# A change to a kernel

A Trainium2 kernel in raw Bass. Each change is traced through the code before it is run; then its result is given, and at the end why.

## The inputs

From the reference program:

~~~python
D_MODEL = 1024
BATCH = 1
SEQ = 512
DEPTH = 1
HEAD_DIM = 64
N_FOX_HEADS = 8
N_SB_HEADS = 8
FOX_WIDTH = N_FOX_HEADS * HEAD_DIM
SB_WIDTH = N_SB_HEADS * HEAD_DIM
MIX_WIDTH = FOX_WIDTH + SB_WIDTH
IN_COLS = 3 * FOX_WIDTH + 3 * SB_WIDTH + N_FOX_HEADS
Q_BLOCK = 128
N_MEM = 256
N_MEM_HEADS = 4
MEM_HEAD_DIM = D_MODEL // N_MEM_HEADS
D_FF = ((8 * D_MODEL // 3 + 255) // 256) * 256
CONV_WIDTH = 3
EPS = 1e-6
DEPTH_2 = 2
CHUNK = 64
N_A = DEPTH_2 // 2
N_B = DEPTH_2 - N_A
GMLP_BLOCK = 128
GATE_DIM = 2 * D_MODEL
A_GROUPS = 8
A_GROUP_DIM = GATE_DIM // A_GROUPS
B_HEADS = 8
QK_NOPE = 128
QK_ROPE = 64
V_HEAD = 128
Q_LORA = 384
KV_LORA = 256
ROPE_THETA = 10000.0
D_FF_2 = 4 * D_MODEL
_drawn_inputs = setup_inputs
def setup_inputs(seed=0):
    out = dict(first_inputs(seed))
    for name, value in second_inputs(seed + 1).items():
        if name != "x":
            out[name + "_2"] = value
    return out
def setup_inputs(seed=0):
    import zlib
    import numpy as np
    out = dict(_drawn_inputs(seed))
    spreads = {}
    factors = {'fox_out_g': 4.748,
     'sb_out_g': 4.637,
     'xattn_norm_g': 8.0,
     'mem_norm_g': 8.0,
     'ffn_norm_g': 4.35,
     'conv_b': 4.477,
     'a_ln_v_g_2': 4.817,
     'a_ln_v_b_2': 8.0,
     'b_q_norm_g_2': 8.0,
     'kv_src_norm_g_2': 4.44,
     'kv_a_norm_g_2': 3.653}
    for name, (base, spread) in spreads.items():
        noise = np.random.default_rng([zlib.crc32(name.encode()), seed]).standard_normal(out[name].shape)
        drawn = base * np.exp(spread * noise) if base else spread * noise
        out[name] = __import__('jax').numpy.asarray(drawn.astype(out[name].dtype))
    for name, factor in factors.items():
        out[name] = (out[name] * factor).astype(out[name].dtype)
    return out
~~~

## The kernel

This version passes the check below. Parts that the changes do not touch are left out, as marked.

~~~python
from contextlib import ExitStack
import numpy as np
import concourse.bass as bass
from concourse import mybir
F32 = mybir.dt.float32
F32R = mybir.dt.float32r
I32 = mybir.dt.int32
ALU = mybir.AluOpType
ACT = mybir.ActivationFunctionType
AX = mybir.AxisListType
P = 128
S = 512
D = 1024
KT = D // P
TT = S // P
# ... lines 16 to 24 left out
NOPE, ROPE, VH = 128, 64, 128
MLA_HEADS = 8
# ... lines 27 to 30 left out
SLOT = 2048
COLS = 256
PIECES = 2
# ... lines 34 to 52 left out
def weight_stream(w):
# ... lines 54 to 58 left out
    def rows(name, granule):
# ... lines 60 to 117 left out
def build(nc, w, out):
# ... lines 119 to 121 left out
    with ExitStack() as ctx:
        def sb(name, shape, dt=F32):
            return ctx.enter_context(nc.sbuf_tensor(name, shape, dt))
        def sem(name):
            return ctx.enter_context(nc.semaphore(name))
        raw = sb("raw", [P, 2, SLOT])
        w_hi = sb("w_hi", [P, 2, SLOT], F32R)
        w_lo = sb("w_lo", [P, 2, SLOT], F32R)
        x = sb("resid", [P, KT, S])
        h_hi = sb("h_hi", [P, KT, S], F32R)
        h_lo = sb("h_lo", [P, KT, S], F32R)
        g_hi = sb("g_hi", [P, 4, S], F32R)
        g_lo = sb("g_lo", [P, 4, S], F32R)
# ... lines 135 to 137 left out
        rstd = sb("rstd", [P, 2, S])
        rstd_col = sb("rstd_col", [P, 12])
        small = sb("small", [P, 48])
        biases = sb("biases", [P, 4, P])
        arena = sb("arena", [P, 21504])
        def at(start, *shape):
            n = int(np.prod(shape))
            v = arena[:, start:start + n]
            if len(shape) == 2:
                return v.rearrange("p (a b) -> p a b", b=shape[1])
            return v
        x_stage, mem_stage = at(0, TT, D), at(14336, MT, D)
# ... lines 150 to 152 left out
        x_squares, mem_squares = at(4096, TT, D), at(10240, MT, D)
        sq, sq_normed = at(0, KT, S), at(4096, KT, S)
        fox_q, fox_k, fox_v = at(0, 8, S), at(4096, 8, S), at(8192, TT, S)
        sb_k, mixed = at(4096, 4, S), at(10240, TT, S)
        squared, row_stats = at(19456, S), at(19968, 80)
        by_feature_sb, squares_sb, pair_sums, diag_sb = at(10240, 4, S), at(18432, S), at(20048, 256), at(18944, S)
        squares_fox, diag_fox = at(20480, S), at(20992, S)
        mem_k, mem_v, sb_v = at(12288, KT, NMEM), at(6144, MT, D), at(14336, TT, S)
        mem_q = at(0, KT, S)
        prob, prob_t, keep = at(16384, 2, S), at(17408, 2, S), at(18432, 2, S)
        sb_keep, sb_prob = at(8192, 3, S), [at(16384, S), at(16896, S), at(9728, S)]
# ... lines 164 to 170 stand in the diff
        bs_all, ws_t, ws_sum, ws_stage = at(16384, 8, P), at(17408, 8, P), at(18432, 8, P), at(8192, 8, P)
        lat_q, lat_kv, lat_sq, rope_q = at(0, 3, S), at(6656, 2, S), at(4096, 5, S), at(4608, 2, S)
        diag, diag_kv = at(19456, 2, S), at(4096, S)
        mla_q, mla_k, mla_v, mla_qr = at(0, 8, S), at(4096, 8, S), at(8192, TT, 1024), at(12288, 8, S)
# ... lines 175 to 181 stand in the diff
        quarters, second_form, final_gain = at(11264, 2, SLOT), at(15360, 1024), at(16384, 8, P)
        first_form, fourth_form, last_r = [at(4096, 1024), at(17408, 1024)], [at(5120, 1024), at(18432, 1024)], at(19456, 4, S)
        y_squares = [at(17408, S), at(17920, S), at(18432, S), at(18944, S)] + [last_g[:, j, :] for j in range(4)]
        causal = biases.rearrange("p a b -> p (a b)")
        y_sums, y_bias = small[:, 32:40], small[:, 40:44]
        neg_max, row_sum, row_inv = small[:, 0:2], small[:, 2:4], small[:, 4:6]
# ... lines 188 to 213 left out
        consts = sem("consts")
        masks_ready = sem("masks_ready")
        sb_masked = sem("sb_masked")
        group_squared = sem("group_squared")
        group_summed = sem("group_summed")
        mix_full = sem("mix_full")
# ... lines 220 to 225 stand in the diff
        w_split_pool = sem("w_split_pool")
        tile_full = sem("tile_full")
        tile_taken = sem("tile_taken")
        vec_t = sem("vec_t")
        hi_done = sem("hi_done")
        h_ready = sem("h_ready")
# ... lines 232 to 272 left out
        def cols_view(t, slot):
            return t[:, slot, :].rearrange("p (k n) -> p k n", n=COLS)
        def rows_view(t, slot):
            return t[:, slot, :].rearrange("p (k n) -> p k n", k=2)
        def quarter_view(t, slot):
            return t[:, slot, :].rearrange("p (k n) -> p k n", k=4)
        def gain(name, i=0):
            c = COLUMN[name] + i
            return vec[:, c:c + 1]
        UNITS = [(h, i) for h in range(8) for i in range(TT)]
        BLOCKS = [(h, i) for i in range(TT) for h in range(HEADS)]
        KEYS_AT = [s for s in range(16) for _ in range(2)]
        SB_VALUES_AT = range(16, 32)
        MEM_VALUES_AT = [s for s in range(8) for _ in range(2)] + list(range(10, 26))
        TURN_AT = (4, 8)
# ... lines 288 to 298 stand in the diff
        four_prob_t = {"fox": [at(17408, S), at(17920, S), at(18944, S), at(20992, S)],
                       "sb": [at(17408, S), at(17920, S), at(18944, S), rstd[:, 1, :]]}
        def prob_t_of(kind, u):
            return four_prob_t[kind][u % 4] if kind in four_prob_t else prob_t[:, u % 2, :]
        def prob_of(kind, u):
            return {"fox": fox_prob, "sb": sb_prob}.get(kind, late_prob)[u % 3]
        def keys(kind, i):
            return NMEM if kind == "mem" else P * (i + 1)
        CHUNKS, ENDS, LOADS, START = [], [], [], []
        passed, loads = 0, [0, 0]
        stream, NOT_SHARED = weight_stream(w)
        def slot_of(c):
            return (c + (c >= NOT_SHARED)) % 2
        for item in stream:
# ... lines 313 to 317 left out
            if item[0] not in ("tiles", "mlp1"):
                slot = slot_of(len(CHUNKS))
# ... lines 320 to 331 left out
        def by_pool(chunks):
            return sum(SHARED[:chunks])
        def split_piece(c, j):
            size, _, _, used = CHUNKS[c]
# ... lines 336 to 357 left out
        class Blocks:
# ... lines 359 to 385 left out
            def up_loads(self, c):
                slot = self.up_slot(c)
# ... lines 388 to 399 left out
            def wait_place(self, engine, p):
# ... lines 401 to 404 left out
                else:
                    c = MLP_AT[self.m] - 2
                    engine.wait_ge(tile_full, ENDS[c if slot_of(c) == self.place[p] // 2 else c + 1])
# ... lines 408 to 418 left out
        block = ctx.enter_context(nc.Block())
        @block.sync
        def _(sp):
# ... lines 422 to 431 left out
            def load_mlp(m):
# ... lines 433 to 435 left out
                def load_up(c):
                    slot = b.up_slot(c)
                    sp.dma_start(cols_view(raw, slot), up_cols[:, :, COLS * c:COLS * c + COLS]).then_inc(w_loaded[slot], 16)
# ... lines 439 to 461 left out
            def wait_split(c):
                sp.wait_ge(w_split, by_vector(c + 1))
                if SHARED[c]:
                    sp.wait_ge(w_split_pool, by_pool(c + 1))
            for c, (_, _, parts, _) in enumerate(CHUNKS):
# ... lines 467 to 472 left out
                if NOT_SHARED <= c < NOT_SHARED + 2:
                    sp.wait_ge(w_split, MLP[0].lows("up", 2 * LAST + 1 - (c - NOT_SHARED), 1))
                elif c >= 2:
                    wait_split(c - 2)
                slot = slot_of(c)
                for dst, src in parts(raw[:, slot, :]):
                    sp.dma_start(dst, src).then_inc(w_loaded[slot], 16)
            load_mlp(1)
            out_tiles = out.rearrange("(t p) n -> p t n", p=P)
            def store(t, half, block, made, n):
                sp.wait_ge(made, n)
                sp.dma_start(out_tiles[:, t, 512 * half:512 * half + 512], block[:, t % 2, :]).then_inc(stored, 16)
# ... lines 485 to 492 left out
        def _(pool):
# ... lines 494 to 496 left out
            G = nc.gpsimd
# ... lines 498 to 511 left out
            G.memset(fox_q[HD:HD + 1, :, :], 1.0).then_inc(q_filled, 1)
# ... lines 513 to 515 left out
            def sum_of_group(g, total):
                pool.wait_ge(group_squared, g + 1)
                G.tensor_tensor(pair_sums, squared[:, 0:256], squared[:, 256:512], ALU.add).then_inc(group_summed, 1)
                pool.wait_ge(group_summed, 2 * g + 1)
                G.tensor_tensor(total, pair_sums[:, 0:P], pair_sums[:, P:256], ALU.add).then_inc(group_summed, 1)
# ... lines 521 to 525 left out
            G.memset(of_pair[HD:P, 0, :, :], 0.0).then_inc(q_filled, 1)
            G.memset(of_pair[0:HD, 1, :, :], 0.0).then_inc(q_filled, 1)
            pool.wait_ge(q_filled, 3)
            sum_of_group(3, squares_fox[:, 384:512])
            for n, (h, i) in enumerate(BLOCKS):
# ... lines 531 to 534 left out
                for j, (what, fill) in enumerate(((sb_keep[:, (len(BLOCKS) + n) % 3, :], 1.0), (sb_prob[(len(BLOCKS) + n) % 3], 0.0))):
                    block = what[:, P * i:P * i + P]
                    if n or j:
                        pool.wait_ge(sb_masked, 2 * n + j)
                    G.affine_select(out=block, in_=block, compare_op=ALU.is_gt, fill=fill, base=0,
# ... lines 540 to 542 left out
            def chunk_rows(n):
                q = q_rows[64 - 64 * (n // 2):128 - 64 * (n // 2), :]
                k = rope_k[n // 2][64 - 64 * (n // 2):128 - 64 * (n // 2), :]
                rows, fill_from = (q, 0) if n % 2 else (k, P // 2)
                pool.wait_ge(mla_ones, 4)
                G.affine_select(out=rows, in_=rows, compare_op=ALU.is_ge, fill=0.0, base=-fill_from,
                                pattern=[[1, S]], channel_multiplier=-P).then_inc(mla_masked, 1)
                pool.wait_ge(mla_masked, 2 * n + 1)
                G.affine_select(out=rows, in_=rows, compare_op=ALU.is_ge, fill=0.0, base=P // 2 - 1 + fill_from,
                                pattern=[[-1, S]], channel_multiplier=P).then_inc(mla_masked, 1)
# ... lines 553 to 563 stand in the diff
                pool.wait_ge(y_squared, j + 1)
                G.tensor_tensor(y, y, first_half, ALU.mult).then_inc(y_gained, 1)
        @block.tensor
        def _(pe):
            chunk, tile, h_n, g_n, stats = Count(), Count(), Count(), Count(), Count()
            unit, group = Count(), Count()
            def wait_chunk():
                pe.wait_ge(w_split, by_vector(chunk.n + 1))
                if SHARED[chunk.n]:
                    pe.wait_ge(w_split_pool, by_pool(chunk.n + 1))
            def next_bank():
                if tile.n >= 4:
                    pe.wait_ge(tile_taken, tile.n - 3)
                return tile_bank[tile.n % 4]
            def full(last):
                last.then_inc(tile_full, 1)
                tile.n += 1
            def split_sum(dst, stationary, moving, arrive=None, part=None):
                n = len(stationary)
                for k in part or range(n):
                    (a_hi, a_lo), (b_hi, b_lo) = stationary[k], moving[k]
                    if arrive is not None:
                        pe.wait_ge(h_ready, arrive + k + 1)
                    nc.tensor.matmul(dst, a_hi, b_hi, start=(k == 0), stop=False)
                    nc.tensor.matmul(dst, a_hi, b_lo, start=False, stop=False)
                    last = nc.tensor.matmul(dst, a_lo, b_hi, start=False, stop=(k == n - 1))
                return last
            def h_tiles(n=KT, first=0, cut=slice(0, S)):
                return [(h_hi[:, first + k, cut], h_lo[:, first + k, cut]) for k in range(n)]
# ... lines 593 to 595 left out
            def w_tiles(n, cut, view=cols_view):
                slot = slot_of(chunk.n)
                return [(view(w_hi, slot)[:, k, cut], view(w_lo, slot)[:, k, cut]) for k in range(n)]
# ... lines 599 to 611 left out
            def token_part(first, half, t, ks, arrive=None):
                if t == 0 and ks[0] == 0:
                    wait_chunk()
                if half == 0 and ks[0] == 0:
                    pe.wait_ge(tile_taken, first + t - 3)
# ... lines 617 to 636 left out
            def back(granule, tiles=range(KT), in_h=False):
                p = granule % 2
                if tiles[0] == 0:
                    wait_chunk()
                    if in_h:
                        pe.wait_ge(h_ready, h_n.n + 2)
                        h_n.n += 2
                    else:
                        pe.wait_ge(g_ready, g_n.n + 2)
                        g_n.n += 2
                moving = h_tiles(2, 2 * granule) if in_h else \
                    [(g_hi[:, 2 * p + k, :], g_lo[:, 2 * p + k, :]) for k in range(2)]
                for n in tiles:
                    dst = next_bank()
                    full(split_sum(dst[:], w_tiles(2, slice(P * n, P * n + P), rows_view), moving))
                if tiles[-1] == KT - 1:
                    chunk.n += 1
            def down():
# ... lines 655 to 657 left out
                for k in range(4):
                    pe.wait_ge(g_ready, g_n.n + k + 1)
                    for n in range(4):
                        if k == 0:
                            pe.wait_ge(tile_taken, first + n - 3)
                        last = split_sum(tile_bank[(first + n) % 4][:], w_tiles(4, slice(P * n, P * n + P), quarter_view),
                                         moving, part=range(k, k + 1))
# ... lines 665 to 686 left out
            def attention(kind, units, scores, values, n_after=lambda s: None, v_tiles=0, late=lambda s: 0):
# ... lines 688 to 692 left out
                for s in range(n + lag + 1):
                    if s < n:
                        u = first + s
                        if s == 0 or late(s - 1) != late(s):
                            pe.wait_ge(tile_taken, v_end - v_tiles - late(s))
# ... lines 698 to 703 left out
                    if 0 <= v < n and (v % 4 == 3 or not in_fours):
# ... lines 705 to 707 left out
                        if v == 3 * in_fours and v_tiles:
                            pe.wait_ge(tile_taken, v_end)
# ... lines 710 to 730 left out
            def several(ops):
                for j, (dst, a, b, first, last) in enumerate(ops):
                    ins = nc.tensor.matmul(dst, a, b, start=first, stop=last)
                return ins
# ... lines 735 to 767 left out
            def mem_keys(piece):
# ... lines 769 to 772 left out
                last = split_sum(dst, w_tiles(KT, slice(P * j, P * j + P)), mem_tiles(),
                                 part=range(2 * quarter, 2 * quarter + 2))
# ... lines 775 to 922 left out
            for k in range(4):
                pe.wait_ge(g_ready, g_n.n + k + 1)
                for n in range(4):
                    if k == 0:
                        pe.wait_ge(tile_taken, first + n - 3)
                    last = split_sum(tile_bank[(first + n) % 4][:], w_tiles(4, slice(P * n, P * n + P), quarter_view),
                                     moving, part=range(k, k + 1))
# ... lines 930 to 1001 left out
            def out_half(n, half):
                wait_chunk()
                for c in range(4):
                    dst = next_bank()
                    for k in range(4):
                        if half == 0 and c == 0:
                            pe.wait_ge(g_ready, g_n.n + k + 1)
                        last = split_sum(dst[:], w_tiles(4, slice(P * c, P * c + P), quarter_view),
                                         [(GATED_HI[n][:, q, :], GATED_LO[n][:, q, :]) for q in range(4)],
                                         part=range(k, k + 1))
# ... lines 1012 to 1075 left out
            def squared_mlp(m):
# ... lines 1077 to 1087 left out
                for k in range(4):
                    pe.wait_ge(w_split, b.lows("down", 0, k // 2))
                    pe.wait_ge(left_ready, 52 * m + 7 * LAST + (1, 1, 2, 3)[k])
                    for i in range(4):
                        if k == 0:
                            pe.wait_ge(tile_taken, first + i - 3)
# ... lines 1094 to 1108 left out
            kv_source = [(g_hi[:, k, :], g_lo[:, k, :]) for k in range(4)] + h_tiles(4, 4)
# ... lines 1110 to 1115 left out
            for p in range(4):
                wait_chunk()
                slot = slot_of(chunk.n)
                views = [t[:, slot, 0:1152].rearrange("p (k n) -> p k n", n=384) for t in (w_hi, w_lo)]
                for j in (2, 0, 1):
                    dst = next_bank()
                    full(split_sum(dst[:], [(views[0][:, k, P * j:P * j + P], views[1][:, k, P * j:P * j + P])
                                            for k in range(3)], h_tiles(3)))
                chunk.n += 1
                if p == 1:
                    stat(lat_sq[:, 3, :], by_col=True, bank=None)
# ... lines 1127 to 1154 stand in the diff
        @block.vector
        def _(dve):
            V = nc.vector
            tile, hi_n, g_n, mine, stats, acts, made = (Count() for _ in range(7))
            sq_n, unit, group = Count(), Count(), Count()
            def keep_order(ins):
                ins.then_inc(own, 1)
                mine.n += 1
            def settle():
                dve.wait_ge(own, mine.n)
            low_n = Count()
            def split_low(pieces=PIECES):
                for _ in range(pieces):
                    if low_n.n < PIECES * len(CHUNKS):
                        c, j = low_n.n // PIECES, low_n.n % PIECES
                        low_n.n += 1
                        if j == 0 or not SHARED[c]:
                            hi, lo, src = split_piece(c, j)
                            dve.wait_ge(w_hi_done, highs(c) + j + 1)
                            V.tensor_tensor(lo, src, hi.bitcast(F32), ALU.subtract).then_inc(w_split, 1)
            def take(fn):
                dve.wait_ge(tile_full, tile.n + 1)
                b = tile_bank[tile.n % 4]
                fn(b).then_inc(tile_taken, 1)
                tile.n += 1
            def low_half(lo, hi, src, scale, ready):
                dve.wait_ge(hi_done, hi_n.n + 1)
                hi_n.n += 1
                if scale is None:
                    V.tensor_tensor(lo, src, hi.bitcast(F32), ALU.subtract).then_inc(ready, 1)
                else:
                    V.scalar_tensor_tensor(lo, src, scale, hi.bitcast(F32), ALU.mult, ALU.subtract).then_inc(ready, 1)
# ... lines 1187 to 1196 left out
            def sum_squares(s, n_tiles):
# ... lines 1198 to 1200 left out
                while n > 1:
                    m = n // 2
                    ins = V.tensor_tensor(s[:, 0:m, :], s[:, 0:m, :], s[:, n - m:n, :], ALU.add)
# ... lines 1204 to 1222 left out
            def back(last=None):
                for n in range(KT):
                    back_tile(n)
                    if last and n >= 1:
                        lo_h(n - 1, last)
                if last:
                    lo_h(KT - 1, last)
# ... lines 1230 to 1243 left out
            def scaled(dst, by, factor=None):
                def fn(b):
                    if factor is None:
                        return V.tensor_tensor(dst, b[:], by, ALU.mult)
                    return V.scalar_tensor_tensor(dst, b[:], factor, by, ALU.mult, ALU.mult)
                return fn
            def attention(kind, units, out_group, between):
                n, per, lag = len(units), GROUP[kind], LAG
                first = unit.n
                for s in range(n + lag + 2):
                    if 0 <= s - 2 < n:
                        u = first + s - 2
                        h, i = units[s - 2]
                        nk = keys(kind, i)
                        if kind == "sb":
                            dve.wait_ge(sb_masked, 2 * (u + 1 - len(BLOCKS)))
                            dve.wait_ge(p_ready, u)
                            k_rev = sb_keep[:, u % 3, 0:nk][:, ::-1]
                            keep_order(V.tensor_tensor_scan(stick[:, S - nk:S][:, ::-1], k_rev, k_rev, 1.0,
                                                            ALU.mult, ALU.min))
                            settle()
                            V.tensor_tensor(prob_of(kind, u)[:, 0:nk], prob_of(kind, u)[:, 0:nk],
                                            stick[:, S - nk + 1:S + 1], ALU.mult).then_inc(p_ready, 1)
                        else:
                            dve.wait_ge(s_taken, u + 1)
                            keep_order(V.reciprocal(row_inv[:, u % 2:u % 2 + 1], row_sum[:, u % 2:u % 2 + 1]))
                            settle()
                            V.tensor_scalar(prob_of(kind, u)[:, 0:nk], prob_of(kind, u)[:, 0:nk],
                                            row_inv[:, u % 2:u % 2 + 1], None, ALU.mult).then_inc(p_ready, 1)
                    if s < n and kind != "sb":
                        u = first + s
                        h, i = units[s]
                        dve.wait_ge(s_full, u + 1)
                        s_tile = s_bank[u % 2][:, 0:keys(kind, i)]
                        if kind == "fox":
                            V.tensor_tensor_reduce(out=s_tile, in0=s_tile, in1=causal[:, S - keys(kind, i):S], scale=-1.0,
                                                   scalar=LARGEST, op0=ALU.add, op1=ALU.min,
                                                   accum_out=neg_max[:, u % 2:u % 2 + 1]).then_inc(s_max, 1)
                        else:
                            V.tensor_reduce(neg_max[:, u % 2:u % 2 + 1], s_tile, AX.X, ALU.max,
                                            negate=True).then_inc(s_max, 1)
                    v = s - lag - 1
                    if 0 <= v < n and v % per == per - 1:
                        dve.wait_ge(pv_done, first + v + 1)
                        out_group(v // per, o_bank)
                        group.n += 1
                    between(s)
                unit.n += n
# ... lines 1292 to 1297 left out
            for j, (done, ready) in enumerate(((w_early_hi, w_early_split), (w_hi_done, w_split))):
                hi, lo, src = early_piece(j)
                dve.wait_ge(done, 1)
                V.tensor_tensor(lo, src, hi.bitcast(F32), ALU.subtract).then_inc(ready, 1)
# ... lines 1302 to 1650 left out
            def rope_angles(step):
                if step == 0:
                    for j in range(2):
                        rows = slice(64 - 64 * j, 128 - 64 * j)
# ... lines 1655 to 1727 left out
            def squared_mlp(m):
# ... lines 1729 to 1736 left out
                for n in range(LAST):
                    hi, forms = 8 * n, 28 * m + 4 * n
# ... lines 1739 to 1743 left out
                    V.tensor_tensor(t1, b12, b11, ALU.subtract).then_inc(form_made, 1)
                    low_left(b, "P1", a11, hi + 2)
                    V.tensor_tensor(s3, a11, a21, ALU.subtract).then_inc(left_made, 1)
                    dve.wait_ge(form_made, forms + 1)
                    V.tensor_tensor(second_form, b22, t1, ALU.subtract).then_inc(form_made, 1)
# ... lines 1749 to 1751 left out
                    V.tensor_tensor(t4, second_form, b21, ALU.subtract).then_inc(form_made, 1)
                    rectified(2)
                    V.tensor_tensor(b12, b22, b12, ALU.subtract).then_inc(form_made, 1)
# ... lines 1755 to 1763 left out
                    V.tensor_tensor(s2, a22, s3, ALU.subtract).then_inc(left_made, 1)
                    V.tensor_tensor(s1, a21, a22, ALU.add).then_inc(left_made, 1)
                    dve.wait_ge(left_made, forms + 2)
                    V.tensor_tensor(s4, a12, s2, ALU.subtract).then_inc(left_made, 1)
# ... lines 1768 to 1794 left out
                dve.wait_ge(tile_taken, tile.n)
                dve.wait_ge(kept_full, 14 * m + 2 * LAST)
                p5, p6, p7 = [sums[name] for name in ("P5", "P6", "P7")]
                if m == 0:
                    p5, p6, p7 = [p.rearrange("p a (c n) -> p (a c) n", n=256) for p in (p5, p6, p7)]
                    c11, c12, c21, c22 = by_half[0][0], by_half[0][1], by_half[1][0], by_half[1][1]
                    part = [slice(0, 2), slice(2, 4)]
                else:
                    c11, c12, c21, c22 = turned_first, sums["P3"], sums["P4"], turned_last
                    part = [0, 1]
# ... lines 1805 to 1809 left out
                for t in range(2):
                    fold_bank(c11[:, part[t], :], "P2", t).then_inc(kept_taken, 1)
# ... lines 1812 to 1858 left out
            def rotated(n, tables, others=lambda: None):
# ... lines 1860 to 1865 left out
                dve.wait_ge(tile_taken, tile.n)
# ... lines 1867 to 1872 left out
            keep_order(V.tensor_tensor(rope_a, rope_a, rope_b, ALU.add))
            settle()
            for j in range(2):
                r = slice(ROPE * j, ROPE * j + ROPE)
                keep_order(V.tensor_tensor(rope_k[j][r, :], rope_a[r, :], rstd[r, 0, :], ALU.mult))
            for p in range(4):
                rotated(1 + p, (rope_q[:, 0, :], rope_q[:, 1, :]), lambda: [take(scaled(mla_q[:, 2 * p + j, :], rstd[:, 1, :], scale)) for j in range(2)])
                for j in range(2):
                    r = slice(ROPE * j, ROPE * j + ROPE)
                    keep_order(V.tensor_tensor(mla_qr[r, 2 * p + j, :], rope_a[r, :], rope_b[r, :], ALU.add))
                if p == 0:
                    sum_squares(lat_sq[:, 3:5, :], 2)
                    for n in range(2):
                        low_half(h_lo[:, 3 + n, :], h_hi[:, 3 + n, :], lat_kv[:, n, :], gain("kv_a_norm_g_2", n),
                                 h_ready)
                if p == 2:
                    finish_rstd(None, rstd_col[:, 8:12])
                    put_on_diagonal(diag_kv, rstd_col[:, 8:12])
# ... lines 1891 to 1918 stand in the diff
                    back_tile((s - 14) % 8)
                if s - 1 in MLA_PIECES:
                    split_low(1)
            attention("mla", UNITS, mla_group, beside_mla)
            back_tile(7)
            low_piece(MLP[1], "up", 0, 0)
            low_piece(MLP[1], "up", 0, 1)
            back("mlp1")
            fold_rest = squared_mlp(1)
            dve.wait_ge(tile_taken, tile.n)
            def take_down(dst):
                take(lambda b: V.tensor_tensor(dst, b[:], dst, ALU.add))
# ... lines 1931 to 1939 left out
            def scale_tokens(y, t, by):
                V.scalar_tensor_tensor(y, y, rstd_col[:, t:t + 1], by, ALU.mult, ALU.mult).then_inc(out_vector, 1)
            for j, t in enumerate(order):
                y = (turned_last if t >= 2 else sums["P3"])[:, t % 2, :]
                dve.wait_ge(tile_full, tile.n + 1)
                V.tensor_tensor(y, banks[j][:], y, ALU.add).then_inc(tile_taken, 1)
# ... lines 1946 to 1949 left out
                V.reciprocal(rstd_col[:, t:t + 1], rstd_col[:, t:t + 1]).then_inc(y_inv, 1)
# ... lines 1951 to 1953 left out
        def _(act):
            A = nc.scalar.activation
# ... lines 1956 to 1961 left out
            def split_high(pieces=PIECES):
                for _ in range(pieces):
                    if high_n.n < PIECES * len(CHUNKS):
                        c, j = high_n.n // PIECES, high_n.n % PIECES
                        hi, _, src = split_piece(c, j)
                        if c == 0:
                            act.wait_ge(w_first[2], 16)
                        elif j == 0:
                            act.wait_ge(w_loaded[slot_of(c)], LOADS[c])
                            if NOT_SHARED <= c < NOT_SHARED + 2:
                                act.wait_ge(tile_full, MLP[0].first_tile["down", c - NOT_SHARED] + 4)
                            elif c >= 2:
                                act.wait_ge(tile_full, ENDS[c - 2])
                        A(hi, src, ACT.Copy).then_inc(w_hi_done, 1)
                        high_n.n += 1
            def beside(steps):
                return lambda s: split_high(1) if s + 1 in steps else None
            def taken(n=1):
                tile.n += n
                act.wait_ge(tile_taken, tile.n)
            def squares(s, n, src):
                A(s[:, n, :], src, ACT.Square).then_inc(sq_done, 1)
            def high_half(dst, src, scale=1.0):
                A(dst, src, ACT.Copy, scale=scale).then_inc(hi_done, 1)
# ... lines 1986 to 2000 left out
            def back(last=False, name=None):
                if not last:
                    tile.n += KT
                    split_high()
                    return
                for n in range(KT):
                    taken()
                    if n == 6:
                        act.wait_ge(tile_full, tile.n + 1)
                    prep(n, name)
                split_high()
            def down(last=False, name=None, then=lambda: None, highs=(split_high, split_high)):
# ... lines 2013 to 2020 left out
                act.wait_ge(tile_full, tile.n)
# ... lines 2022 to 2029 left out
            def attention(kind, units, n_after=lambda s: None, n_group=lambda g: None):
                n, per, lag = len(units), GROUP[kind], LAG
                first = unit.n
                for s in range(n + lag + 2):
                    if 0 <= s - lag < n:
                        u = first + s - lag
                        h, i = units[s - lag]
                        nk = keys(kind, i)
                        act.wait_ge(pt_full, u + 1)
                        back_by = 4 if kind in four_prob_t else 2
                        if u >= back_by:
                            act.wait_ge(pv_done, u - back_by + 1)
                        A(prob_t_of(kind, u)[:, 0:nk], pt_bank[:, 0:nk], ACT.Copy).then_inc(pt_taken, 1)
                    if s < n:
                        u = first + s
                        h, i = units[s]
                        nk = keys(kind, i)
                        if kind == "sb":
                            act.wait_ge(s_full, u + 1)
                        else:
                            act.wait_ge(s_max, u + 1 - (0 if kind == "fox" else len(BLOCKS)))
                        if u >= lag:
                            act.wait_ge(pt_full, u - lag + 1)
                        src, dst = s_bank[u % 2][:, 0:nk], prob_of(kind, u)[:, 0:nk]
                        if kind == "sb":
                            A(dst, src, ACT.Sigmoid)
                            A(sb_keep[:, u % 3, 0:nk], src, ACT.Sigmoid, scale=-1.0).then_inc(s_taken, 1)
                        else:
                            total = row_sum[:, u % 2:u % 2 + 1]
                            A(dst, src, ACT.Exp, scale=-1.0 if kind == "fox" else 1.0,
                              bias=neg_max[:, u % 2:u % 2 + 1], accum_out=total).then_inc(s_taken, 1)
                    v = s - lag - 1
                    if 0 <= v < n and v % per == per - 1:
                        n_group(v // per)
                    n_after(s)
                unit.n += n
# ... lines 2066 to 2076 left out
            hi, _, src = early_piece(0)
            A(hi, src, ACT.Copy).then_inc(w_early_hi, 1)
            act.wait_ge(own, 1)
            for n in range(KT):
# ... lines 2081 to 2086 left out
                if n == 0:
                    act.wait_ge(w_first[1], 16)
                    hi, _, src = early_piece(1)
# ... lines 2090 to 2224 left out
            def gelu_values(n):
                for t in range(TT):
# ... lines 2227 to 2230 left out
                    A(v, v, ACT.Gelu).then_inc(act_out, 1)
                    acts.n += 1
            def gelu_u(n):
                A(gm_u[:, n, :], gm_u[:, n, :], ACT.Gelu).then_inc(act_out, 1)
# ... lines 2235 to 2246 left out
            A(ln_std, ln_std, ACT.Sqrt, bias=eps_t).then_inc(act_out, 1)
# ... lines 2248 to 2273 left out
            def high_piece(b, kind, n, j=0):
# ... lines 2275 to 2284 left out
                A(b.ring(w_hi, kind, n, j), b.source(kind, n, j), ACT.Copy).then_inc(w_hi_done, 1)
            def high_left(b, n, product, j, made, used):
# ... lines 2287 to 2290 left out
                A(left_form(g_hi, product), last_s[:, j, :].rearrange("p (k n) -> p k n", k=2), ACT.Copy).then_inc(left_hi, 1)
            def square_tile(b, n, j):
                act.wait_ge(tile_taken, b.first_tile["up", 2 * n + j // 2] + j % 2 + 1)
                cut = slice(0, 256 if j < 2 and n < LAST else S)
                A(last_g[:, j, :], last_r[:, j, :], ACT.Square)
                A(g_hi[:, j, cut], last_r[:, j, cut], ACT.Square).then_inc(left_hi, 1)
            def squared_mlp(m):
# ... lines 2298 to 2300 left out
                for n in range(LAST):
# ... lines 2302 to 2307 left out
                    if m == 0 and n == 6:
                        for j, table in enumerate((rope_cos, rope_sin)):
                            made.n += 1
                            act.wait_ge(t_made, made.n)
                            A(table, turned[:, j, :], ACT.Sin).then_inc(act_out, 1)
# ... lines 2313 to 2362 left out
            split_high()
            def copy_rope(n):
                act.wait_ge(tile_full, tile.n + 1)
                if n >= 2:
                    act.wait_ge(rope_used, n - 1)
                for q in range(4):
                    A(rope_raw[32 * q:32 * q + 32, n % 2, :], tile_bank[tile.n % 4][32 * (q ^ 1):32 * (q ^ 1) + 32, :],
                      ACT.Copy).then_inc(rope_copied, 1)
            root(rstd[:, 1, :], None, stat_bank[:], None, Q_LORA)
            split_high()
            copy_rope(0)
            tile.n += 1
            for n in range(2):
                high_half(h_hi[:, 3 + n, :], lat_kv[:, n, :], gain("kv_a_norm_g_2", n))
            for p in range(4):
                copy_rope(1 + p)
                tile.n += 3
                if p == 2:
# ... lines 2381 to 2396 stand in the diff
            high_up(1, 1)
            squared_mlp(1)
            start_down = tile.n
            def sum_of_squares(j, y):
                act.wait_ge(tile_taken, start_down + j + 1)
                A(y_squares[j], y, ACT.Square, accum_out=y_sums[:, j:j + 1]).then_inc(y_squared, 1)
# ... lines 2403 to 2405 left out
            A(y_bias, y_sums[:, 0:4], ACT.Identity, scale=1.0 / D, bias=eps_t).then_inc(act_own, 1)
            act.wait_ge(act_own, 3)
            for j, t in enumerate((2, 3, 0, 1)):
                sum_of_squares(4 + j, (turned_last if t >= 2 else sums["P3"])[:, t % 2, :])
                A(rstd_col[:, t:t + 1], y_sums[:, 4 + j:5 + j], ACT.Sqrt, scale=1.0 / D, bias=y_bias[:, t:t + 1])\
                 .then_inc(y_std, 1)
                if t < 2:
# ... lines 2413 to 2415 left out
                    A(y, y, ACT.Copy, scale=rstd_col[:, t:t + 1]).then_inc(out_scalar, 1)
def kernel(**inputs):
# ... lines 2418 to 2429 left out
    rows = dict(a)
# ... lines 2431 to 2450 left out
~~~

## The check

Each version is built for the chip and then run in the instruction-level simulator with its race detector on. The run must end, and the outputs must be finite and agree with the reference within bounds. A version can fail by a data race, a semaphore race, a deadlock, NaN or inf, wrong values, a read of memory that it has not written, or a refusal by the build. The simulator fills memory that was never written with NaN and refuses most reads of bytes that still belong to an earlier tile.

## Change 1, to the kernel above

~~~diff
--- before.py
+++ after.py
@@ -164,7 +164,6 @@
         t_buf, r_buf, t_four = at(19456, 2, S), at(20480, 2, S), at(19456, 4, S)
         stick = at(20480, S + 1)
         f_z, f_a = at(12800, S), at(13312, S)
-        rstd_kv = at(17408, S)
         mix_rs = row_stats[:, 0:4]
         conv_u, conv_y, conv_s = at(4096, 4, S + 2), at(6656, 4, S), at(8704, 2, S)
         gm_v, gm_u = at(0, TT, GATE), at(8192, 16, S)
@@ -175,7 +174,9 @@
         rope_k, rope_cos, rope_sin, rope_raw = [at(18432, S), biases.rearrange("p a b -> p (a b)")], at(18944, S), at(17920, S), at(16384, 2, S)
         ang, turned, turns, pos_i = at(16384, S), at(16896, 2, S), at(9728, S), at(9216, S)
         rope_a, rope_b = at(20480, S), at(20992, S)
-        q_rows = at(10240, S)
+        q_rows, rstd_kv = at(10240, S), rstd[:, 0, :]
+        both_rows, key_rows = h_hi[:, 5, :], [h_hi[:, 6, :], h_hi[:, 7, :]]
+        low_high_rows, high_mask_rows = [h_lo[:, 7, :], h_hi[:, 2, :]], [h_lo[:, 5, :], h_lo[:, 6, :]]
         last_g, last_s = at(0, 4, S), at(2048, 4, S)
         sums = {name: at(4096 + 1024 * j, 2, S) for j, name in enumerate(("P3", "P4", "P5", "P6", "P7"))}
         turned_first, turned_last = at(9216, 2, S), at(10240, 2, S)
@@ -220,6 +221,8 @@
         mixed_ready = sem("mixed_ready")
         mla_ones = sem("mla_ones")
         mla_masked = sem("mla_masked")
+        mla_high = sem("mla_high")
+        mla_low = sem("mla_low")
         w_loaded = [sem("w_loaded0"), sem("w_loaded1")]
         w_hi_done = sem("w_hi_done")
         w_split = sem("w_split")
@@ -288,11 +291,22 @@
         MIX_AT = range(26, 34)
         MEM_UNITS = [(h, i) for h in range(MEM_HEADS) for i in range(TT)]
         FOX_PIECES, SB_PIECES = (5, 6, 9, 10, 13, 14, 18, 20, 27, 28, 33, 34), (1, 2, 7, 8, 10, 12, 22, 23, 27, 29)
-        MEM_PIECES, MLA_PIECES = (2, 3, 14, 15, 18, 19), (5, 6, 22, 23, 30, 31)
+        MEM_PIECES, MLA_PIECES = (2, 3, 14, 15, 18, 19), (14, 15, 22, 23, 30, 31)
         MEM_LOWS = (3, 4, 15, 16, 18, 19)
         GATED_HI = [g_hi[:, 0:4, :], h_hi[:, 0:4, :], h_hi[:, 4:8, :], g_hi[:, 0:4, :]]
         GATED_LO = [g_lo[:, 0:4, :], h_lo[:, 0:4, :], h_lo[:, 4:8, :], g_lo[:, 0:4, :]]
         GROUP = {"fox": HEADS, "sb": HEADS, "mem": 2, "mla": TT}
+        KV_AT = (1, 2, 4, 5, 7, 8, 10, 11)
+        def head_halves(h):
+            if h % 2 == 0:
+                return (h_hi[:, 0, :], h_lo[:, 0, :]), (h_hi[:, 1, :], h_lo[:, 1, :])
+            if h < 4:
+                return (g_hi[:, 2, :], g_lo[:, 2, :]), (g_hi[:, 3, :], g_lo[:, 3, :])
+            return (h_hi[:, 3, :], h_lo[:, 3, :]), (h_hi[:, 4, :], h_lo[:, 4, :])
+        def own_rows(h):
+            return slice(ROPE * (h % 2), ROPE * (h % 2) + ROPE)
+        def other_rows(h):
+            return own_rows(h + 1)
         LAG = 3
         fox_prob = [at(16384, S), at(16896, S), at(18432, S)]
         late_prob = [at(16384, S), at(16896, S), at(18944, S)]
@@ -553,11 +567,36 @@
                 pool.wait_ge(mla_masked, 2 * n + 2)
             for n in range(4):
                 chunk_rows(n)
+            def low_of_head(h):
+                (q_hi, q_lo), (k_hi, k_lo) = head_halves(h)
+                rows = own_rows(h)
+                pool.wait_ge(mla_high, 6 + 4 * h + 4)
+                pool.wait_ge(mla_low, 2 + 3 * h)
+                for n, (lo, src, hi) in enumerate(((q_lo, mla_q[:, h, :], q_hi), (k_lo, mla_k[:, h, :], k_hi),
+                                                   (low_high_rows[h % 2][rows, :], mla_qr[rows, h, :],
+                                                    high_mask_rows[h % 2][rows, :]))):
+                    if n == 2:
+                        pool.wait_ge(mla_low, 2 + 3 * h + 2)
+                    G.tensor_tensor(lo, src, hi.bitcast(F32), ALU.subtract).then_inc(mla_low, 1)
             for c in range(NOT_SHARED, len(CHUNKS)):
+                if c == NOT_SHARED + 10:
+                    pool.wait_ge(mla_high, 6)
+                    pool.wait_ge(w_split_pool, by_pool(c))
+                    for h in range(2):
+                        rows = own_rows(h)
+                        G.tensor_tensor(key_rows[h][rows, :], rope_k[h][rows, :], both_rows[rows, :].bitcast(F32), ALU.subtract)\
+                         .then_inc(mla_low, 1)
+                    low_of_head(0)
                 if SHARED[c]:
                     hi, lo, src = split_piece(c, 1)
                     pool.wait_ge(w_hi_done, highs(c) + 2)
+                    if c == NOT_SHARED + 10:
+                        pool.wait_ge(mla_low, 5)
                     G.tensor_tensor(lo, src, hi.bitcast(F32), ALU.subtract).then_inc(w_split_pool, 1)
+            pool.wait_ge(w_split_pool, by_pool(len(CHUNKS)))
+            for h in range(1, MLA_HEADS):
+                low_of_head(h)
+            pool.wait_ge(mla_low, 2 + 3 * MLA_HEADS)
             pool.wait_ge(gain_loaded, 16)
             first_half = final_gain[:, 0:4, :].rearrange("p a b -> p (a b)")
             for j, y in enumerate([turned_first[:, t, :] for t in range(2)]):
@@ -1127,28 +1166,44 @@
             spread(7, stat_bank[:], diag_kv)
             pe.wait_ge(h_ready, h_n.n + 2)
             h_n.n += 2
-            for c in range(2):
-                wait_chunk()
-                for h in range(4):
-                    dst = next_bank()
-                    full(split_sum(dst[:], w_tiles(2, slice(256 * h, 256 * h + P), rows_view), h_tiles(2, 3)))
-                slot = slot_of(chunk.n)
-                vals = [tuple(rows_view(t, slot)[:, k, :].rearrange("p (h n) -> p h n", n=256)[:, :, P:256]
-                              for t in (w_hi, w_lo)) for k in range(2)]
-                for t in range(TT):
-                    dst = next_bank()
+            def kv_tile(j):
+                if j == 0:
+                    wait_chunk()
+                dst = next_bank()
+                if j < 4:
+                    full(split_sum(dst[:], w_tiles(2, slice(256 * j, 256 * j + P), rows_view), h_tiles(2, 3)))
+                else:
+                    t, slot = j - 4, slot_of(chunk.n)
+                    vals = [tuple(rows_view(w, slot)[:, k, :].rearrange("p (h n) -> p h n", n=256)[:, :, P:256]
+                                  for w in (w_hi, w_lo)) for k in range(2)]
                     full(split_sum(dst[:].rearrange("p (h n) -> p h n", n=P),
                                    h_tiles(2, 3, slice(P * t, P * t + P)), vals))
-                chunk.n += 1
+                if j == 7:
+                    chunk.n += 1
+            for j in range(8):
+                kv_tile(j)
+            kv_end = tile.n + 8
             def mla_scores(h, i, dst):
-                n = P * (i + 1)
-                return several([(dst, mla_q[:, h, P * i:P * i + P], mla_k[:, h, 0:n], True, False),
-                                (dst, mla_qr[:, h, P * i:P * i + P], rope_k[h % 2][:, 0:n], False, True)])
+                n, block = P * (i + 1), slice(P * i, P * i + P)
+                if i == 0:
+                    pe.wait_ge(mla_low, 2 + 3 * (h + 1))
+                    if h == 4:
+                        pe.wait_ge(tile_taken, kv_end)
+                (q_hi, q_lo), (k_hi, k_lo) = head_halves(h)
+                return several([(dst, q_hi[:, block], k_hi[:, 0:n], True, False),
+                                (dst, q_hi[:, block], k_lo[:, 0:n], False, False),
+                                (dst, q_lo[:, block], k_hi[:, 0:n], False, False),
+                                (dst, low_high_rows[h % 2][:, block], both_rows[:, 0:n], False, False),
+                                (dst, high_mask_rows[h % 2][:, block], key_rows[h % 2][:, 0:n], False, True)])
             def mla_values(h, i, pt):
                 return several([(o_bank[:, P * i:P * i + P], mla_v[:, k, P * h:P * h + P],
                                  pt[:, P * k:P * k + P], k == 0, k == i) for k in range(i + 1)])
-            attention("mla", UNITS, mla_scores, mla_values,
-                      lambda s: back((s - 13) // 8, [(s - 13) % 8]) if s >= 13 else None, v_tiles=4)
+            def beside_mla(s):
+                if s in KV_AT:
+                    kv_tile(KV_AT.index(s))
+                if s >= 13:
+                    back((s - 13) // 8, [(s - 13) % 8])
+            attention("mla", UNITS, mla_scores, mla_values, beside_mla, v_tiles=4)
             back(2, [7])
             back(3)
             squared_mlp(1)
@@ -1891,28 +1946,24 @@
                 if p < 3:
                     split_low()
             dve.wait_ge(rows_ready, 5)
-            for c in range(2):
-                for h in range(4):
-                    take(scaled(mla_k[:, 4 * c + h, :], rstd_kv))
-                    if (c, h) == (0, 2):
-                        split_low()
-                    if c == 0 and h % 2:
-                        j = h // 2
-                        rows = slice(64 - 64 * j, 128 - 64 * j)
-                        dve.wait_ge(mla_masked, 8)
-                        keep_order(V.tensor_copy(mla_qr.rearrange("p (a j) n -> p j a n", j=2)[rows, j, :, :],
-                                                 q_rows[rows, :].rearrange("p (a n) -> p a n", a=1).to_broadcast([64, 4, S])))
-                if c == 0:
-                    settle()
-                for t in range(TT):
-                    take(lambda b: V.tensor_scalar(mla_v[:, t, 512 * c:512 * c + 512], b[:],
-                                                   rstd_col[:, 8 + t:9 + t], None, ALU.mult))
-                if c == 0:
+            settle()
+            def take_kv(c, j):
+                if j < 4:
+                    take(scaled(mla_k[:, 4 * c + j, :], rstd_kv))
+                else:
+                    take(lambda b: V.tensor_scalar(mla_v[:, j - 4, 512 * c:512 * c + 512], b[:],
+                                                   rstd_col[:, 4 + j:5 + j], None, ALU.mult))
+            for j in range(8):
+                take_kv(0, j)
+                if j == 2:
                     split_low()
+            split_low()
             def mla_group(g, b):
                 lows_done()
                 V.tensor_copy(t_buf[:, g % 2, :], b[:]).then_inc(o_taken, 1)
             def beside_mla(s):
+                if s - 1 in KV_AT:
+                    take_kv(1, KV_AT.index(s - 1))
                 if s >= 12 and s % 8 == 4:
                     lows_of_group(s // 8 - 1)
                 if s >= 14:
@@ -2381,16 +2432,42 @@
                     root(None, rstd_col[:, 8:12], None, col_bank[:, 0:4], KV_LORA)
                 split_high()
             take_row(7, rstd_kv, stat_bank[:])
+            keys_start = tile.n
+            def high_of_mla(dst, src):
+                A(dst, src, ACT.Copy).then_inc(mla_high, 1)
+            def high_of_head(h, part):
+                (q_hi, _), (k_hi, _) = head_halves(h)
+                if part == 0:
+                    act.wait_ge(tile_taken, keys_start + h % 4 + 1 + 8 * (h // 4))
+                    high_of_mla(q_hi, mla_q[:, h, :])
+                    high_of_mla(k_hi, mla_k[:, h, :])
+                else:
+                    high_of_mla(high_mask_rows[h % 2][own_rows(h), :], mla_qr[own_rows(h), h, :])
+                    high_of_mla(low_high_rows[h % 2][other_rows(h), :], mla_qr[own_rows(h), h, :])
+            act.wait_ge(tile_taken, keys_start - 3)
+            act.wait_ge(mla_masked, 8)
+            for h in range(2):
+                high_of_mla(both_rows[own_rows(h), :], rope_k[h][own_rows(h), :])
+                high_of_mla(key_rows[h][other_rows(h), :], rope_k[h][other_rows(h), :])
+                high_of_mla(high_mask_rows[h][other_rows(h), :], q_rows[other_rows(h), :])
+            act.wait_ge(tile_full, keys_start)
+            high_of_head(0, 0)
+            high_of_head(0, 1)
             split_high()
             tile.n += 16
             start_tile_2, start_group_2 = tile.n, 16
+            def beside_mla(s):
+                if s % 4 < 2 and s // 4 + 1 < MLA_HEADS:
+                    high_of_head(s // 4 + 1, s % 4)
+                if s + 1 in MLA_PIECES:
+                    split_high(1)
             def mla_split(g):
                 if g % 2:
                     act.wait_ge(o_taken, start_group_2 + g + 1)
                     if g // 2 >= 2:
                         act.wait_ge(tile_full, start_tile_2 + 8 * (g // 2 - 1))
                     hi_g(g // 2, from_t=False)
-            attention("mla", UNITS, beside(MLA_PIECES), mla_split)
+            attention("mla", UNITS, beside_mla, mla_split)
             high_up(1, 0)
             tile.n += 24
             back(True, "mlp1")
~~~

### Trace

1. Hunks in order.
 - `rstd_kv` moves from arena 17408 to `rstd[:, 0, :]`. New names are `both_rows`, `key_rows`, `low_high_rows` and `high_mask_rows`, in h_hi tiles 2, 5, 6, 7 and h_lo tiles 5, 6, 7.
 - Semaphores `mla_high` and `mla_low` are added.
 - `MLA_PIECES` moves its first pair from 5, 6 to 14, 15. `KV_AT`, `head_halves` and the row helpers appear.
 - Pool gains the low subtractions.
 - PE moves the second kv chunk inside attention and forms scores from five products.
 - DVE drops the `q_rows` copies into `mla_qr`, the `mla_masked` wait and the `settle()` before the values. It gains a `settle()` after `rows_ready`.
 - ACT gains the high copies, among them two reads of `q_rows`.

2. Is the score algebra right? For h=0, own rows are 0:64 and other rows 64:128.
 - `low_high_rows · both_rows` gives q_lo·k_hi on own rows. On other rows it gives q_hi times `rope_k[1][64:128]`, the same rotary key, since both row halves come from `rope_a[r]*rstd[r,0]`.
 - `high_mask_rows · key_rows` gives q_hi·k_lo plus mask times mask.
 - `chunk_rows` puts the q mask for j=0 at rows 64:128, which is `other_rows(0)`.
 The values are as intended. The flags are True first and stop last, within one group.

3. Counts.
 - `mla_high`: six from the key loop, then four per head. Pool waits for 10 at h=0 and 38 at h=7; ACT reaches 6+32=38.
 - `mla_low`: two, then three per head. PE waits for 5 at h=0 and 26 at h=7, and Pool's last wait is 26.
 Each semaphore is incremented by one engine. These agree.

4. Are the h and g tiles free when overwritten?
 - Early ACT writes go to h_hi 5..7 and h_lo 5, 6, last read by the kv_a products. `act.wait_ge(tile_taken, keys_start - 3)` comes after those.
 - h_hi 0, 1 and 2 are read by `h_tiles(3)`. `act.wait_ge(tile_full, keys_start)` precedes `high_of_head(0, 0)`, which covers that.
 - Head 2 reuses h_hi 0, 1 at s=4. ACT has by then waited for `s_max` of unit 4, so head 0's units 0..3 have ended on PE, whose matmuls complete in order.
 - Head 5 takes h_hi 3, 4 at s=16. That is after unit 16, where PE waits `tile_taken, kv_end`, past the last kv tile at s=11.
 - g tiles 2, 3 are rewritten by `hi_g(1)` only at group 3, after head 3.

5. Are the interleaved tiles in one order? PE makes kv tiles at s=1,2,4,5,7,8,10,11. DVE takes them at 2..12, and `back_tile` begins at 14. ACT asks for `keys_start + 9` at s=12 for head 4, which was key 0 of the second chunk, taken at s=2. The first high piece now falls at s=13, after the second kv chunk's end at s=11. Nothing waits in a circle here.

6. Could Pool block head 1? After chunk NOT_SHARED+10 the loop continues before `low_of_head(1)`. If later chunks were SHARED, Pool would wait for highs made at s=13, while unit 4 needs head 1's lows. The definition of `SHARED` is left out, so this stays open and carries no finding.

7. Is `mla_qr` visible to ACT? DVE's new `settle()` precedes `take_kv(0, 0)`, and ACT waits for that tile's `tile_taken` before reading `mla_qr`. Copies between partition halves also appear in `copy_rope`, on this same engine. Ordered and legal.

8. Who still uses `q_rows`, and for how long? `q_rows` is arena 10240..10751. `mla_v = at(8192, TT, 1024)` places t=2 at 8192+2048=10240, so `mla_v[:, 2, 0:512]` is exactly the bytes of `q_rows`. DVE writes it in `take_kv(0, 6)`, where j-4=2 and c=0. Before the change, DVE itself copied `q_rows` and ran `settle()` before the values; both are gone. The reader is now ACT: `high_of_mla(high_mask_rows[h][other_rows(h), :], q_rows[other_rows(h), :])`, the third and sixth of its copies, reading rows 64:128 and then 0:64.

9. What makes DVE's seventh take wait for those copies?
 - `dve.wait_ge(rows_ready, 5)` is met at latest by `take_row(7, ...)`, which stands ahead of the copies in ACT's stream.
 - `settle()` waits only on DVE's own count.
 - `take` waits for `tile_full`. PE's tiles 0..6 wait for `wait_chunk` of the first kv chunk, `h_ready`, and `tile_taken` through `next_bank`. None is incremented by ACT after its copies, and PE has no `mla_high` wait.

10. Does `split_low()` at j==2 supply an order through `w_hi_done`? Working back from the end, the six MLA pieces are the last three output chunks, and the split after j=7 pairs with ACT's `split_high()` after the copies (first output chunk). The one at j==2 pairs with ACT's split at p=3 (second kv chunk), ahead of `take_row`, so it is already done. Were it the later chunk, ACT would need `tile_full` of all eight kv tiles, which DVE could not reach at j=2. The split after j=7 comes too late to protect j=6.

11. Does Pool supply it? Pool's `mla_high` wait is at NOT_SHARED+10. That block includes `low_of_head(0)`, which needs head 0's key tile, so it cannot gate the first kv chunk. DVE waits on neither `mla_high` nor `mla_low`. ACT's read and DVE's write of arena 10240..10751 have no edge. The Trainium skill's overview says engines run in parallel and synchronize only through semaphores, so likely timing (six ACT copies against seven tiles) is not an order.

12. Weighing: the arithmetic, counts and tile reuse hold. The first fault met is the unordered pair of ACT reading `q_rows` and DVE overwriting it as `mla_v[:, 2, 0:512]`. It exists on every schedule as a missing edge, though wrong values need ACT to lag. The possible Pool hang rests on lines left out. The forecast is that the race detector reports a data race on those bytes.

Verdict before the run: it fails with a data race (chance of passing: 27 in 100).

### Result

The version failed with a data race.

~~~text
RaceCondition: Single-core race (core 0)
WRITE(arena) without proper synchronization with prior op READ(arena) which is Activation instruction #911, but this WRITE is only synchronized with Activation instructions through #908.
Prior Instruction I-17555 : ACT Activation out=[dt.float32r@h_lo_set+264704:[[4096, 64], [1, 512]]] in=[dt.float32@arena_set+1386496:[[21504, 64], [1, 512]], 0, 1, 0] func=ActivationFunctionType.Copy  update:S[mla_high]++1
Current Instruction I-14598 : DVE TensorScalarPtr wait:S[tile_full]>=411 out=[dt.float32@arena_set+10240:[[21504, 128], [1, 512]]] in=[dt.float32@bank2_set:[[512, 128], [1, 512]], dt.float32@rstd_col_set+10:[[12, 128], [1, 1]]] op0=AluOpType.mult reverse0=False op1=AluOpType.bypass reverse1=False apply_transpose=False is_tensor_scalar_addr=False is_scalar_tensor_tensor=False is_tensor_tensor_scan=False negate_second_output=False  update:S[tile_taken]++1
~~~

## Trying a fix

Steps 8, 9 and 11 found it. I-17555 reads `q_rows` at partition 64, column 10240, into h_lo tile 5; I-14598 writes `mla_v[:, 2, 0:512]`, synchronized through #908, before #911. DVE needs `mla_high` at six, which also covers the sixth copy.

~~~diff
--- before.py
+++ after.py
@@ -1955,4 +1955,6 @@
                                                    rstd_col[:, 4 + j:5 + j], None, ALU.mult))
             for j in range(8):
+                if j == 6:
+                    dve.wait_ge(mla_high, 6)
                 take_kv(0, j)
                 if j == 2:
~~~

Six counts `mla_high` exactly through both reads of `q_rows`, and ACT's earlier wait for `mla_masked` carries Pool's writes along. ACT needs no kv take before those six copies, so the wait closes no circle; later increments follow on ACT itself. The remaining risk is hidden behind the race: step 6's possible deadlock over later shared chunks, which rests on the left-out `SHARED`. A pass is more likely than not. Chance of passing: 68 in 100.

The patched version passed the check.

The run confirms the added wait in the simulator; the patched version was not run on a chip. The patch cures the fault: the sixth `mla_high` increment belongs to the last read of `q_rows`, so the count is no larger than needed. It gives up only that DVE's work from `take_kv(0, 6)` on may run ahead of those copies.

## Why change 1 failed

The Trainium skill's overview states the deciding rule: engines run in parallel and synchronize only through semaphores. Before the change, DVE's own copies of `q_rows` and the `settle()` after them stood ahead of the values that overwrite it, so one engine's order and its own count were enough. On a chip where ACT lags, the mask rows would take value data (not run).

The trace in hindsight. Steps 8 to 11 decided it, and they hold. One remark in step 7 is false: `copy_rope` exchanges the 32-row blocks `q` and `q ^ 1`, which stay inside one half of the partitions, so it is no precedent for the copies between halves; the patched version does run those copies. Recounted: 38 for `mla_high`, 26 for `mla_low` and `keys_start + 9` hold. Step 6 left a possible Pool hang open because the definition of `SHARED` is not printed; the patched version keeps that loop and ends, so the simulator does not meet it. Step 10 counted chunks back from the end over a stream that is partly left out; the message agrees with its result.

To carry over. When a read of a reused arena range moves to another engine, look up which later tile overlays those bytes, and check that semaphore waits, directly or through another engine, order its writer after the new reader's read. The old reader's program order and `settle()` no longer protect the range.
